# A change to a kernel

A Trainium2 kernel in raw Bass. Each change is traced through the code before it is run; then its result is given, and at the end why.

## The inputs

From the reference program:

~~~python
D_MODEL = 1024
BATCH = 1
SEQ = 512
DEPTH = 1
HEAD_DIM = 64
A_HEADS = 8
A_KV = 2
A_GROUP = A_HEADS // A_KV
A_WINDOW = 128
B_HEADS = 8
B_KV = 2
B_GROUP = B_HEADS // B_KV
CMP_LEN = 32
CMP_STRIDE = 16
CMP_HIDDEN = 256
SLC_LEN = 64
SLC_TOPK = 16
B_WINDOW = 512
Q_BLOCK = 128
REL_BUCKETS = 32
REL_MAX_EXACT = 16
REL_MAX_DIST = 128
PEER_HEADS = 8
PEER_KEYS = 128
PEER_EXPERTS = PEER_KEYS * PEER_KEYS
PEER_QDIM = 256
PEER_HALF = PEER_QDIM // 2
PEER_TOPK = 16
PEER_CHUNK = 128
PLE_DIM = 256
EPS = 1e-6
A_QW = A_HEADS * HEAD_DIM
A_KVW = A_KV * HEAD_DIM
B_QW = B_HEADS * HEAD_DIM
B_KVW = B_KV * HEAD_DIM
IN_SPLIT_SIZES = (A_QW, A_KVW, A_KVW, B_QW, B_KVW, B_KVW, B_KVW, B_KVW, B_KVW, B_KVW, 3 * B_HEADS, 2 * D_MODEL)
IN_COLS = sum(IN_SPLIT_SIZES)
kernel_name = "hybrid_swa_nsa_peer_block"
_drawn_inputs = setup_inputs
def setup_inputs(seed: int = 0) -> dict:
    key = jax.random.key(seed)
    ks = jax.random.split(key, 32)
    f32 = jnp.float32
    def nrm(k, shape, scale):
        return jax.random.normal(k, shape, f32) * scale
    L, D = DEPTH, D_MODEL
    return {
        'x': nrm(ks[0], (BATCH, SEQ, D), 1.0),
        'p': nrm(ks[1], (DEPTH, BATCH, SEQ, PLE_DIM), 1.0),
        'g_mix': 1.0 + nrm(ks[2], (L, D), 0.05),
        'w_in': nrm(ks[3], (L, D, IN_COLS), D ** -0.5),
        'a_sink': nrm(ks[4], (L, A_KV, A_GROUP), 0.5),
        'rel_bias': nrm(ks[5], (REL_BUCKETS, A_HEADS + B_HEADS), 0.5),
        'cmp_pos': nrm(ks[6], (L, CMP_LEN, HEAD_DIM), 0.1),
        'cmp_k_w1': nrm(ks[7], (L, CMP_LEN * HEAD_DIM, CMP_HIDDEN), (CMP_LEN * HEAD_DIM) ** -0.5),
        'cmp_k_w2': nrm(ks[8], (L, CMP_HIDDEN, HEAD_DIM), CMP_HIDDEN ** -0.5),
        'cmp_v_w1': nrm(ks[9], (L, CMP_LEN * HEAD_DIM, CMP_HIDDEN), (CMP_LEN * HEAD_DIM) ** -0.5),
        'cmp_v_w2': nrm(ks[10], (L, CMP_HIDDEN, HEAD_DIM), CMP_HIDDEN ** -0.5),
        'w_up_a': nrm(ks[11], (L, A_QW, D), A_QW ** -0.5),
        'w_up_b': nrm(ks[12], (L, B_QW, D), B_QW ** -0.5),
        'w_o': nrm(ks[13], (L, D, D), D ** -0.5),
        'g_ffn': 1.0 + nrm(ks[14], (L, D), 0.05),
        'peer_wq': nrm(ks[15], (L, D, PEER_HEADS * PEER_QDIM), D ** -0.5),
        'peer_k1': nrm(ks[16], (L, PEER_KEYS, PEER_HALF), PEER_HALF ** -0.5),
        'peer_k2': nrm(ks[17], (L, PEER_KEYS, PEER_HALF), PEER_HALF ** -0.5),
        'peer_u': nrm(ks[18], (L, PEER_EXPERTS, D), D ** -0.5),
        'peer_v': nrm(ks[19], (L, PEER_EXPERTS, D), 0.5),
        'g_ple': 1.0 + nrm(ks[20], (L, D), 0.05),
        'w_ple_gate': nrm(ks[21], (L, D, D), D ** -0.5),
        'w_ple': nrm(ks[22], (L, PLE_DIM, D), PLE_DIM ** -0.5),
        'g_final': 1.0 + nrm(ks[23], (D,), 0.05),
    }
def setup_inputs(seed=0):
    import zlib
    import numpy as np
    out = dict(_drawn_inputs(seed))
    spreads = {}
    factors = {'a_sink': 6.374, 'g_ple': 6.548}
    for name, (base, spread) in spreads.items():
        noise = np.random.default_rng([zlib.crc32(name.encode()), seed]).standard_normal(out[name].shape)
        drawn = base * np.exp(spread * noise) if base else spread * noise
        out[name] = __import__('jax').numpy.asarray(drawn.astype(out[name].dtype))
    for name, factor in factors.items():
        out[name] = (out[name] * factor).astype(out[name].dtype)
    return out
~~~

## The kernel

This version passes the check below. Parts that the changes do not touch are left out, as marked.

~~~python
import math
from contextlib import ExitStack
import numpy as np
import concourse.bass as bass
from concourse import mybir
D = 1024
S = 512
P = 128
TILES = S // P
KC = D // P
HALF = 512
DH = 64
HEADS = 8
GROUPS = 2
REP = HEADS // GROUPS
BUCKETS, MAX_EXACT, MAX_DIST = 32, 16, 128
CMP_LEN, CMP_STRIDE, CMP_HID = 32, 16, 256
NCMP = S // CMP_STRIDE - CMP_LEN // CMP_STRIDE + 1
LPAIR = CMP_LEN // 2
PK = 128
PH = 8
# ... lines 22 to 25 left out
NEG = -1e30
SCALE = DH ** -0.5
RUNS = [(0, 1, 16), (1, 1, 8), (2, 1, 5), (3, 1, 4), (4, 1, 3), (5, 3, 2), (8, 8, 1)]
NCAND = sum(na * nb for _, na, nb in RUNS)
LOW_RUNS = [(0, 1, 0, 8), (1, 1, 0, 4), (2, 2, 0, 2), (4, 4, 0, 1)]
HIGH_RUNS = [(0, 1, 8, 16), (1, 1, 4, 8), (2, 1, 2, 5), (3, 1, 2, 4), (4, 1, 1, 3), (5, 3, 1, 2), (8, 8, 0, 1)]
NLOW = sum(na * (b1 - b0) for _, na, b0, b1 in LOW_RUNS)
ROW_LEN = [nb for _, na, nb in RUNS for _ in range(na)]
ROW_START = [sum(ROW_LEN[:r]) for r in range(TK)]
PICK_ORDER = [h * TK + k for h0, h1, k0 in ((0, 4, 0), (4, 8, 0), (0, 8, 8)) for h in range(h0, h1)
              for k in range(k0, k0 + 8)]
# ... lines 37 to 45 stand in the diff
B_WQ0 = B_UP1 + KC
B_WO1 = B_WQ0 + 2 * PH
B_WQ1 = B_WO1 + KC
NBLK = B_WQ1 + 2 * PH
NPACK = B_UP1 + 2 * PH
RING = 5
SLOTS = 8
NG = 2
DT = (TILES - NG) * P
CHUNKS = PK
# ... lines 56 to 63 left out
HT = 2 * P
# ... lines 65 to 78 left out
def build(nc, a, out):
    f32, i32, u32 = mybir.dt.float32, mybir.dt.int32, mybir.dt.uint32
    ALU, ACT, AX = mybir.AluOpType, mybir.ActivationFunctionType, mybir.AxisListType
    V, T, A, G = nc.vector, nc.tensor, nc.scalar, nc.gpsimd
    ctx = ExitStack()
    with ctx:
        def sb(name, shape, dt=f32):
            return ctx.enter_context(nc.sbuf_tensor(name, shape, dt))
        def sem(name):
            return ctx.enter_context(nc.semaphore(name))
# ... lines 89 to 94 left out
        w2 = small[:, 56:312].rearrange("p (v h d) -> p v h d", v=2, h=2)
# ... lines 96 to 98 left out
        stat = sb("stat", [P, 64])
        dots = sb("dots", [P, NG, COLS])
        wts = sb("wts", [P, NG, COLS])
        relb = sb("relb", [BUCKETS + 1, 2 * HEADS])
        epsc = sb("epsc", [P, 1])
# ... lines 104 to 107 left out
        def place(start, shape, dt=None):
            n = int(np.prod(shape))
            assert start + n <= ARENA, (start, shape)
            v = ar[:, start:start + n]
            if dt is not None:
                v = v.bitcast(dt)
            if len(shape) == 2:
                v = v.rearrange("p (a b) -> p a b", a=shape[0])
            if len(shape) == 3:
                v = v.rearrange("p (a b c) -> p a b c", a=shape[0], b=shape[1])
            return v, start + n
        XS, ODD, SRG = 40960, 45056, 46080
        H2 = 32768
        SL = H2 + 2 * D
        xs, _ = place(XS, [TILES, D])
        ring, _ = place(ODD, [RING, D])
        odd, _ = place(ODD, [D])
        stream, end = place(SRG, [SRING, D])
        assert end == ARENA
        early, _ = place(SL, [TILES, D])
# ... lines 128 to 136 left out
        hT, at = place(at, [KC, S])
# ... lines 138 to 143 left out
        rbias, _ = place(at, [S + P])
        sw, at = place(at, [3, REP, S])
        pts, at = place(at, [4, S])
        gT, at = place(at, [2, 2, GROUPS * NCMP])
        kcT, at = place(at, [NCMP])
        vcs, at = place(at, [GROUPS, DH])
# ... lines 150 to 156 left out
        cm, cme = place(at, [2, LPAIR, GROUPS * NCMP])
        gz, at = place(at, [2, KC, 2 * HT])
        assert cme <= SL and at <= XS
        mixed, _ = place(0, [CHUNKS, DT])
        h2T0, _ = place(0, [KC, HT])
        s12_0, _ = place(2048, [2 * PH, PK])
        s12_1, _ = place(4096, [2 * PH, PK])
        qT, _ = place(8192, [2 * PH, HT])
        scr_0, _ = place(12288, [D])
        gffn, _ = place(13312, [D])
        mT, _ = place(64 * DT, [KC, S])
# ... lines 168 to 199 left out
        assert ra == 120 * DT
        pickT, _ = place(ODD, [4, DT])
        hot1, ha = place(XS, [2, WGRP, P])
        hot2, ha = place(ha, [2, WGRP, P])
        assert ha == XS + NG * D
        wpg, ta = place(0, [KC, D])
        wple, ta = place(ta, [2, D])
        pT, ta = place(ta, [2, S])
        gfin, ta = place(ta, [D])
        tT, ta = place(ta, [2, KC, P])
# ... lines 210 to 216 stand in the diff
        dot_rows = [psum[:, 2 * t:2 * t + 2, :].rearrange("p a b -> p (a b)") for t in range(NG)]
        def chunk_scores(c):
            return ps[6 + c % 2][:, 0:DT]
# ... lines 220 to 225 left out
        rdram = nc.dram_tensor("bias_rows", (2 * HEADS, S + P), f32, kind="Internal").ap()
        xdram = nc.dram_tensor("late_rows", (TILES, P, D), f32, kind="Internal").ap()
        x_loaded = [sem(f"x_loaded{t}") for t in range(TILES)]
        consts_loaded = sem("consts_loaded")
        rel_loaded = sem("rel_loaded")
        mask_row_set = sem("mask_row_set")
        block_loaded = [sem(f"block_loaded{i}") for i in range(RING)]
        wo_block_used = sem("wo_block_used")
        pool_consts_set = sem("pool_consts_set")
# ... lines 235 to 240 stand in the diff
        windows_ready = sem("windows_ready")
        bias_rows_ready = sem("bias_rows_ready")
        bias_rows_out = sem("bias_rows_out")
        bias_rows_stored = sem("bias_rows_stored")
        bias_tiles_loaded = sem("bias_tiles_loaded")
        cmp_hidden_ready = sem("cmp_hidden_ready")
        cmp_gelu_ready = sem("cmp_gelu_ready")
        cmp_made = sem("cmp_made")
        cmp_out = sem("cmp_out")
        scores_ready = sem("scores_ready")
# ... lines 251 to 312 left out
        BATCH = [(n, rh, br) for n in range(TILES) for rh in range(PAIR) for br in range(4)]
        SWA, SLC, WIN, CMP = range(4)
# ... lines 315 to 324 left out
            return q // 2 + 1, (q + 1) // 2
        def stream_used(i):
            return (dense_scores, i + 1) if i < CHUNKS else (values_made, i - CHUNKS + 1)
# ... lines 328 to 337 stand in the diff
                return up_made, b - B_UP0 + 1
            if b < B_UP1:
                return (wo_block_used, b - B_WO0 + 1) if b < B_UP1 - 1 else (wo_ready, 4)
# ... lines 341 to 347 left out
        def packed(b):
# ... lines 349 to 352 left out
            if b < B_WO1:
                return B_UP1 + b - B_WQ0
            if b < B_WQ1:
# ... lines 356 to 361 stand in the diff
        TURN_BANK = (2, 6, 2, 6)
        EMBED = (0, 4, 0, 4)
        block = ctx.enter_context(nc.Block())
        @block.sync
        def _(sp):
            for t in range(TILES):
                sp.dma_start(xs[:, t, :], a["x"][t * P:(t + 1) * P, :]).then_inc(x_loaded[t], 16)
            sp.dma_start(small[:, :], a["small"]).then_inc(consts_loaded, 16)
            sp.dma_start(relb[0:BUCKETS, :], a["rel_bias"]).then_inc(rel_loaded, 16)
            sp.dma_start(hot[:, :], a["hot"]).then_inc(rel_loaded, 16)
            for b in range(NBLK):
# ... lines 373 to 379 stand in the diff
                    for h in range(2 * HEADS):
                        w = 2 * P if h < HEADS else S
                        dst = biasA[:, h, :] if h < HEADS else biasB[:, h - HEADS, :]
                        src = bass.AP(tensor=rdram.tensor, offset=h * (S + P), ap=[[1, P], [1, w]])
                        sp.dma_start(dst, src).then_inc(bias_tiles_loaded, 16)
                if b == B_UP0:
                    sp.wait_ge(heads_out, PAIR * TILES)
                    sp.dma_start(gffn, a["g_ffn"]).then_inc(consts_loaded, 16)
                if b == B_WQ1 + RING - 1:
                    sp.wait_ge(wo_added, 2 * TILES)
                    for t in range(TILES):
                        sp.dma_start(xdram[t, :, :], xs[:, t, :]).then_inc(rows_stashed, 16)
            for i in range(2 * CHUNKS):
                if i < SRING:
                    sp.wait_ge(*used_up(NBLK - 1 - (NBLK - 2 - i) % RING))
# ... lines 395 to 398 left out
                if i == CHUNKS + SRING - 1:
                    sp.wait_ge(mix_made, WG)
                    for t in range(NG):
                        sp.dma_start(xs[:, t, :], xdram[t, :, :]).then_inc(rows_back, 16)
# ... lines 403 to 416 left out
            for t in range(NG, TILES):
                sp.dma_start(xs[:, t, :], xdram[t, :, :]).then_inc(rows_back, 16)
            for o, t in enumerate(ORDER):
                sp.wait_ge(tile_done, o + 1)
                sp.dma_start(out[t * P:(t + 1) * P, :], xs[:, t, :]).then_inc(out_stored, 16)
            sp.wait_ge(out_stored, 16 * TILES)
        @block.gpsimd
        def _(pool):
            G.memset(epsc[:, :], EPS).then_inc(pool_consts_set, 1)
# ... lines 426 to 432 left out
            G.affine_select(out=cmask, in_=cmask, compare_op=ALU.is_ge, fill=NEG, base=-(CMP_LEN - 1),
                            pattern=[[P, TILES], [-CMP_STRIDE, NCMP]], channel_multiplier=1).then_inc(pool_consts_set, 1)
# ... lines 435 to 441 left out
            def gather(n):
# ... lines 443 to 451 left out
                if n == SLOTS - 2:
                    pool.wait_ge(rows_stashed, 16 * TILES)
                    pool.wait_ge(rows_normed, 2 * TILES)
# ... lines 455 to 464 left out
        def _(act):
            nac = [0]
            def after(ins):
                nac[0] += 1
                ins.then_inc(act_step, 1)
                act.wait_ge(act_step, nac[0])
# ... lines 471 to 480 stand in the diff
                A.activation(hT[:, k, :], ps[k][:, :], ACT.Copy, scale=gmix[:, k:k + 1]).then_inc(hT_ready, 1)
            for j in range(11):
# ... lines 483 to 491 stand in the diff
            act.wait_ge(proj_out, 11 + TILES)
# ... lines 493 to 498 stand in the diff
                for q in range(PAIRS[i], PAIRS[i + 1]):
                    if q % 2 == 0:
                        act.wait_ge(probs_turned, q + 1)
                        if q >= 4:
                            act.wait_ge(values_added, q - 3)
                        A.activation(pts[0:rowsn, q % 4, :], ps[5 + q % 2][0:rowsn, :], ACT.Copy).then_inc(turned_out_act, 1)
            for i in range(len(BATCH) + 2):
                if i >= 2:
                    pt_evac(i - 2)
                if i < len(BATCH):
                    n, rh, br = BATCH[i]
                    w = NCMP if br == CMP else P * len(key_tiles(n, br))
                    act.wait_ge(max_ready, i + 1)
                    if br == SWA:
                        A.activation(esk[:, i, :], esk[:, i, :], ACT.Exp)
                    for r in range(REP):
                        last = A.activation(sw[:, i % 3, r, 0:w], sw[:, i % 3, r, 0:w], ACT.Exp,
                                            bias=nm[:, i, r:r + 1], accum_out=den[:, i, r:r + 1])
# ... lines 517 to 523 left out
            for h in range(2):
                for m in range(0, KC, 2):
                    A.activation(gz[:, h, m:m + 2, :], gz[:, h, m:m + 2, :], ACT.Sigmoid).then_inc(gate_sig, 1)
            def peer_norm(t0, t1):
# ... lines 528 to 530 left out
                A.activation(stat[:, 12 + t0:12 + t1], stat[:, 8 + t0:8 + t1], ACT.Sqrt, scale=1.0 / D,
                             bias=epsc[:, :]).then_inc(rms_ready, 1)
            def turned_evac(h2T, h):
                for b in range(4):
                    act.wait_ge(rows_turned, KC + 4 * h + b + 1)
                    A.activation(h2T[:, 2 * b:2 * b + 2, :], ps[4 * h + b].rearrange("p (a b) -> p a b", a=2),
                                 ACT.Copy).then_inc(hT_ready, 1)
# ... lines 538 to 553 left out
            def gate_exp(t):
                act.wait_ge(gate_args_ready, t + 1)
                A.activation(gdif[:, t, :], gdif[:, t, :], ACT.Exp).then_inc(gate_exps_ready, 1)
            def tail_norm(o):
                t = ORDER[o]
                act.wait_ge(sum_out, o + 1)
                A.activation(tjunk, xs[:, t, :], ACT.Square, accum_out=stat[:, 16 + t:17 + t]).then_inc(tail_rms, 1)
                act.wait_ge(tail_rms, 2 * o + 1)
                A.activation(stat[:, 32 + t:33 + t], stat[:, 16 + t:17 + t], ACT.Sqrt, scale=1.0 / D, bias=epsc[:, :]).then_inc(tail_rms, 1)
            def tail_gate(o):
                t = ORDER[o]
                act.wait_ge(tail_rrms, o + 1)
                for c in range(2):
                    act.wait_ge(tail_gate_made, 2 * o + c + 1)
                    A.activation(tsig[:, o % 2, c * HALF:(c + 1) * HALF], ps[TURN_BANK[o] + c], ACT.Sigmoid,
                                 scale=stat[:, 36 + t:37 + t]).then_inc(tail_gate_ready, 1)
            def tail_last_norm(o):
                t = ORDER[o]
                act.wait_ge(tail_added, o + 1)
                A.activation(tjunk, xs[:, t, :], ACT.Square, accum_out=stat[:, 20 + t:21 + t]).then_inc(final_rms, 1)
                act.wait_ge(final_rms, 2 * o + 1)
                A.activation(stat[:, 40 + t:41 + t], stat[:, 20 + t:21 + t], ACT.Sqrt, scale=1.0 / D, bias=epsc[:, :]).then_inc(final_rms, 1)
# ... lines 576 to 583 left out
            def gelu_dots(t):
                act.wait_ge(row_used, COLS * (t + 1))
                A.activation(dots[:, t, :], dots[:, t, :], ACT.Gelu_apprx_tanh).then_inc(gelu_ready, 1)
# ... lines 587 to 603 left out
            def part_hots(g):
                if g >= 2:
                    act.wait_ge(mix_made, g - 1)
                for j in range(WGRP):
                    tok = WGRP * g + j
                    last = A.activation(hot2[:, g % 2, j, :], iota[:, :], ACT.Abs, scale=-1.0,
                                        bias=pickT[:, 1, tok:tok + 1])
                last.then_inc(hot2_apart, 1)
            def gate_hots(g):
                act.wait_ge(hot2_apart, g + 1)
                for j in range(WGRP):
                    tok = WGRP * g + j
                    last = A.activation(hot2[:, g % 2, j, :], hot2[:, g % 2, j, :], ACT.Relu,
                                        scale=pickT[:, 3, tok:tok + 1], bias=pickT[:, 2, tok:tok + 1])
                last.then_inc(hot2_gated, 1)
            for c in range(CHUNKS):
                if c == 8:
                    act.wait_ge(experts_known, 3)
                if c == TURN_AT:
                    act.wait_ge(picks_turned, 2)
                    A.activation(pickT[:, 0:2, :], ps[4].rearrange("p (a b) -> p a b", a=2), ACT.Copy).then_inc(picks_out, 1)
                    A.activation(pickT[:, 2, :], ps[5][:, 0:DT], ACT.Copy).then_inc(picks_out, 1)
                    A.activation(pickT[:, 3, :], ps[5][:, 0:DT], ACT.Copy, scale=-1.0).then_inc(picks_out, 1)
# ... lines 627 to 630 left out
                if 0 <= g + 1 < WG:
                    if g == -1:
                        act.wait_ge(rows_stashed, 16 * TILES)
# ... lines 634 to 658 left out
        def _(dve):
            ndv = [0]
            def after(ins):
                ndv[0] += 1
# ... lines 663 to 668 stand in the diff
            V.memset(rbias[0:HEADS, 2 * P - 1:S + P], NEG).then_inc(bias_rows_out, 1)
            dve.wait_ge(pool_consts_set, 6)
            off = 0
            for a0, na, b0, b1 in LOW_RUNS + HIGH_RUNS:
                for x in range(na):
# ... lines 674 to 683 stand in the diff
                for g in range(GROUPS):
                    src = ps[j % 8][g * DH:(g + 1) * DH, :]
                    for par in range(2):
                        v = bass.AP(tensor=src.tensor, offset=src.offset + par,
                                    ap=[list(src.ap[0]), [2, LPAIR], [CMP_STRIDE, NCMP]])
# ... lines 689 to 699 stand in the diff
                return v.rearrange("p (g r) -> p g r", g=GROUPS)[:, :, 2 * rh:2 * rh + 2]
            def scores(i):
                n, rh, br = BATCH[i]
                if i >= 3:
                    dve.wait_ge(probs_turned, PAIRS[i - 2])
                if br == CMP:
                    dve.wait_ge(scores_ready, 4 * i + 4)
                    src = psum[:, 0:2, 0:2 * NCMP].rearrange("p g (r c) -> p g r c", r=2)
                    mask = cmask[:, n, :].unsqueeze(1).unsqueeze(1).broadcast_to([P, 2, 2, NCMP])
                    dst = sw[:, i % 3, :, 0:NCMP].rearrange("p (g r) c -> p g r c", g=2)
                    V.tensor_tensor(dst, src, mask, ALU.add).then_inc(scores_biased, 4)
                    dve.wait_ge(scores_biased, 4 * i + 4)
                    after(V.tensor_reduce(mx[:, i, :], sw[:, i % 3, :, 0:NCMP], AX.X, ALU.max))
                    V.tensor_scalar(nm[:, i, :], mx[:, i, :], NEG / 10, -1.0, ALU.max, ALU.mult).then_inc(max_ready, 1)
                    return
                w = P * len(key_tiles(n, br))
                for j in range(4):
# ... lines 717 to 719 left out
                    bias = (biasA if br == SWA else biasB)[:, h, w - 1::-1]
                    dve.wait_ge(scores_ready, 4 * i + j + 1)
                    V.tensor_tensor_reduce(out=sw[:, i % 3, u, 0:w], in0=ps[j][:, 0:w], in1=bias,
                                           scale=1.0, scalar=sink[:, h:h + 1] if br == SWA else NEG,
                                           op0=ALU.add, op1=ALU.max, accum_out=mx[:, i, u:u + 1]).then_inc(scores_biased, 1)
                dve.wait_ge(scores_biased, 4 * i + 4)
                ins = V.tensor_scalar(nm[:, i, :], mx[:, i, :], -1.0, None, ALU.mult)
                if br == SWA:
                    after(ins)
                    ins = V.tensor_tensor(by_group(esk[:, i, :]), heads_of(sink, rh), by_group(nm[:, i, :]), ALU.add)
                ins.then_inc(max_ready, 1)
            def row_scales(i):
# ... lines 732 to 736 left out
                if br == SWA:
                    V.reciprocal(scl[:, i, :], den[:, i, :]).then_inc(scale_ready, 1)
# ... lines 739 to 741 left out
                V.tensor_tensor(by_group(scl[:, i, :]), by_group(rcp[:, i, :]),
                                heads_of(gsig[:, n, k * HEADS:(k + 1) * HEADS], rh), ALU.mult).then_inc(scale_ready, 1)
# ... lines 744 to 758 left out
            dve.wait_ge(bias_tiles_loaded, 16 * 2 * HEADS)
            dve.wait_ge(pool_consts_set, 6)
            dve.wait_ge(proj_out, 11 + TILES + 1)
            for i in range(len(BATCH) + 2):
                if 1 <= i <= len(BATCH):
                    row_scales(i - 1)
                if i >= 2:
                    first_two = min(PAIRS[i - 2] + 2, PAIRS[i - 1])
# ... lines 767 to 772 stand in the diff
            def merge(h, m):
                i = KC * h + m
                dve.wait_ge(gate_sig, 4 * h + m // 2 + 1)
                dve.wait_ge(up_made, i + 1)
                after(V.tensor_tensor(gz[:, h, m, :], gz[:, h, m, :], ps[4 + m % 4], ALU.mult))
                V.tensor_tensor(mT[:, m, h * HT:(h + 1) * HT], gz[:, h, m, 0:HT], gz[:, h, m, HT:2 * HT],
                                ALU.add).then_inc(merged, 1)
            def add_mixer(t):
                for c in range(2):
                    dve.wait_ge(wo_ready, 2 * t + c + 1)
# ... lines 783 to 789 stand in the diff
                                           ALU.mult, ALU.mult).then_inc(rows_normed, 1)
            for m in range(KC):
                merge(0, m)
# ... lines 793 to 865 left out
            def split(t):
# ... lines 867 to 870 left out
                V.scalar_tensor_tensor(i2, i1, -float(PK), e, ALU.mult, ALU.add).then_inc(split_ready, 1)
# ... lines 872 to 884 left out
            def tail_scale(o):
                t = ORDER[o]
                dve.wait_ge(tail_rms, 2 * o + 2)
                V.reciprocal(stat[:, 36 + t:37 + t], stat[:, 32 + t:33 + t]).then_inc(tail_rrms, 1)
            def tail_turned(o):
                for c in range(2):
                    dve.wait_ge(tail_turned_pe, 2 * o + c + 1)
                    V.tensor_tensor(tT[:, o % 2, 4 * c:4 * c + 4, :], ps[TURN_BANK[o] + c].rearrange("p (a b) -> p a b", a=4),
                                    gple[:, 4 * c:4 * c + 4].unsqueeze(2).broadcast_to([P, 4, P]), ALU.mult).then_inc(tail_lhs_ready, 1)
            def tail_add(o):
# ... lines 895 to 901 left out
                V.tensor_tensor(xs[:, t, :], xs[:, t, :], tsig[:, o % 2, :], ALU.add).then_inc(tail_added, 1)
            def tail_out(o):
# ... lines 904 to 906 left out
                V.scalar_tensor_tensor(xs[:, t, :], xs[:, t, :], stat[:, 44 + t:45 + t], gfin,
                                       ALU.mult, ALU.mult).then_inc(tile_done, 1)
            def add_dense(t):
                if t == NG:
                    dve.wait_ge(rows_back, 16 * TILES)
# ... lines 912 to 934 left out
            def dot(t, k):
# ... lines 936 to 938 left out
                V.tensor_tensor_reduce(out=row_slot(n), in0=dot_rows[t], in1=row_slot(n),
                                       scale=1.0, scalar=0.0, op0=ALU.mult, op1=ALU.add,
                                       accum_out=dots[:, t, col:col + 1]).then_inc(row_used, 1)
            def weigh(t):
                dve.wait_ge(gelu_ready, t + 1)
                V.tensor_tensor(wts[:, t, :], dots[:, t, :], gate[:, t * COLS:(t + 1) * COLS],
                                ALU.mult).then_inc(weights_ready, 1)
                dve.wait_ge(weights_ready, t + 1)
            early_sum = psum[:, 0:2, :].rearrange("p a b -> p (a b)")
            def sum_early(k):
# ... lines 949 to 952 left out
                if k == 0:
                    V.tensor_scalar(early_sum, row_slot(n), w, None, ALU.mult).then_inc(row_used, 1)
                    return
                V.scalar_tensor_tensor(early_sum, row_slot(n), w, early_sum, ALU.mult, ALU.add).then_inc(row_used, 1)
            def accumulate(t, k):
# ... lines 958 to 962 left out
                if k == k0 + 1:
                    V.tensor_scalar(odd, row, w, None, ALU.mult).then_inc(row_used, 1)
# ... lines 965 to 967 left out
                V.scalar_tensor_tensor(to, row, w, to, ALU.mult, ALU.add).then_inc(row_used, 1)
            def close(t):
# ... lines 970 to 973 left out
                V.tensor_tensor(xs[:, t, :], xs[:, t, :], odd, ALU.add).then_inc(sum_out, 1)
            def apply_mix(g):
# ... lines 976 to 979 left out
                V.tensor_tensor(at, at, mix_bank(g).rearrange("p (j c) -> p c j", j=WGRP)[:, 0:c0, :],
                                ALU.mult).then_inc(mix_applied, 1)
            def apply_late(c):
# ... lines 983 to 987 left out
                V.tensor_tensor(mixed[:, c, 0:late], mixed[:, c, 0:late], late_gelu[:, c % LATE, 0:late],
                                ALU.mult).then_inc(late_applied, 1)
# ... lines 990 to 1041 left out
            dve.wait_ge(rows_stashed, 16 * TILES)
# ... lines 1043 to 1089 left out
        @block.tensor
        def _(pe):
            def arrive(b):
# ... lines 1093 to 1147 stand in the diff
                w = P * len(kts)
                for rr in range(2):
                    r = 2 * rh + rr
# ... lines 1151 to 1153 left out
                    for g in range(GROUPS):
                        half = slice(g * DH, (g + 1) * DH)
                        q = qk[half, r if br == SWA else 5 + r, n * P:(n + 1) * P]
                        if br == CMP:
                            T.matmul(ps[g][:, rr * NCMP:(rr + 1) * NCMP], q, kcT[half, :],
                                     start=True, stop=True).then_inc(scores_ready, 1)
                        else:
                            k = qk[half, {SWA: 4, SLC: 9, WIN: 10}[br], kts[0] * P:kts[0] * P + w]
                            T.matmul(ps[2 * rr + g][:, 0:w], q, k, start=True, stop=True).then_inc(scores_ready, 1)
            def weigh_values(i):
# ... lines 1164 to 1176 left out
                def apply(x):
# ... lines 1178 to 1180 left out
                    for g in range(GROUPS):
# ... lines 1182 to 1187 left out
                        last = T.matmul(ps[7][g * DH:(g + 1) * DH, side:side + HT], val,
# ... lines 1189 to 1194 left out
                if i + 2 < len(BATCH):
                    queries_keys(i + 2)
                    for part in range(4):
                        gate_part(i + 2, part)
                if br == SWA and i:
                    pe.wait_ge(heads_out, i // 4)
                for x in range(len(kts)):
# ... lines 1202 to 1209 stand in the diff
                    arrive(B_MG + m)
                    if m:
                        pe.wait_ge(gate_out, m)
                last = T.matmul(ps[4], blk(B_MG + m)[:, k * P:(k + 1) * P], hT[:, k, :],
                                start=(k == 0), stop=(k == KC - 1))
                if k == KC - 1:
                    last.then_inc(gate_made, 1)
            for i in range(2):
# ... lines 1218 to 1223 stand in the diff
                for m in range(KC):
                    i = KC * h + m
                    b = (B_UP1 if h else B_UP0) + m
                    arrive(b)
                    if i >= 4:
                        pe.wait_ge(merged, i - 3)
                    for j in range(2):
                        for c in range(4):
                            last = T.matmul(ps[4 + m % 4][:, j * HT:(j + 1) * HT],
                                            blk(b)[:, (4 * j + c) * P:(4 * j + c + 1) * P],
# ... lines 1234 to 1248 left out
            def turn(h):
                pe.wait_ge(rows_normed, TILES + 2 * h + 2)
                for b in range(4):
# ... lines 1252 to 1256 left out
                    last.then_inc(rows_turned, 1)
# ... lines 1258 to 1266 left out
            def queries(h, h2T):
                pe.wait_ge(hT_ready, KC + 4 * h + 4)
# ... lines 1269 to 1283 left out
            pe.wait_ge(heads_out, PAIR * TILES)
# ... lines 1285 to 1395 left out
OUT_SHAPE = (1, S, D)
def lay_out(i):
# ... lines 1398 to 1400 left out
    def by_chunk(w, cols):
        return w[:, cols].reshape(KC, P, len(cols)).transpose(1, 0, 2).reshape(P, -1)
    q_a, k_a, v_a, q_b = 0, 512, 640, 768
    k_c, v_c, k_s, v_s, k_w, v_w, b_g, m_g = 1280, 1408, 1536, 1664, 1792, 1920, 2048, 2072
    pair = lambda base, r: np.concatenate([ar(DH) + base + r * DH, ar(DH) + base + (r + REP) * DH])
    run = lambda base: ar(P) + base
    zcols = [pair(q_a, r) for r in range(REP)] + [run(k_a)] + [pair(q_b, r) for r in range(REP)]
    zcols += [run(k_s), run(k_w), run(k_c), run(v_c)]
    blocks = [by_chunk(w_in, c) for c in zcols]
# ... lines 1410 to 1419 stand in the diff
    up = up.reshape(2, GROUPS, REP, DH, D).transpose(0, 2, 1, 3, 4).reshape(2 * HEADS * DH, D)
    blocks += [by_chunk(up, run(m * P)) for m in range(KC)]
    blocks += [f["w_o"][0][k * P:(k + 1) * P] for k in range(KC)]
    blocks += [by_chunk(f["peer_wq"][0], run(j * P)) for j in range(2 * PH)]
    assert len(blocks) == NPACK
    pos = f["cmp_pos"][0].T
    w2 = np.stack([f["cmp_k_w2"][0].reshape(2, P, DH), f["cmp_v_w2"][0].reshape(2, P, DH)])
    small = np.concatenate([
        f["g_mix"][0].reshape(KC, P).T, f["g_ple"][0].reshape(KC, P).T, np.concatenate([pos, pos]),
        np.broadcast_to(f["a_sink"][0].reshape(1, HEADS), (P, HEADS)),
        w2.transpose(2, 0, 1, 3).reshape(P, -1),
        f["peer_k1"][0].T, f["peer_k2"][0].T], axis=1)
# ... lines 1432 to 1461 left out
~~~

## The check

Each version is built for the chip and then run in the instruction-level simulator with its race detector on. The run must end, and the outputs must be finite and agree with the reference within bounds. A version can fail by a data race, a semaphore race, a deadlock, NaN or inf, wrong values, a read of memory that it has not written, or a refusal by the build. The simulator fills memory that was never written with NaN and refuses most reads of bytes that still belong to an earlier tile.

## Change 1, to the kernel above

~~~diff
--- before.py
+++ after.py
@@ -37,9 +37,9 @@
 ZT = 13
 NAT_COLS = 3 * 128 + 24
 NATB = 4
-B_W1 = ZT
-B_NAT = B_W1 + 8
-B_MG = B_NAT + NATB
+B_NAT = ZT
+B_W1 = B_NAT + NATB
+B_MG = B_W1 + 8
 B_UP0 = B_MG + 2 * KC
 B_WO0 = B_UP0 + KC
 B_UP1 = B_WO0 + KC
@@ -210,7 +210,8 @@
         tsig, ta = place(ta, [2, D])
         tjunk, ta = place(ta, [D])
         assert ta <= 68 * DT
-        hot, _ = place(0, [S + P])
+        hot, hot_end = place(cme, [S + P])
+        assert hot_end <= SL
         hot = hot[0:BUCKETS + 1, :]
         psum = ctx.enter_context(nc.psum_tensor("psum", [P, 8, HALF], f32))
         ps = [psum[:, i, :] for i in range(8)]
@@ -235,6 +236,9 @@
         rms_ready = sem("rms_ready")
         rows_normed = sem("rows_normed")
         rows_turned = sem("rows_turned")
+        squares_ready = sem("squares_ready")
+        nat_block_used = sem("nat_block_used")
+        cmp_block_used = sem("cmp_block_used")
         hT_ready = sem("hT_ready")
         proj_ready = sem("proj_ready")
         proj_out = sem("proj_out")
@@ -328,10 +332,11 @@
         def used_up(b):
             if b < ZT:
                 return proj_ready, b + 1
-            if b < B_NAT:
-                return cmp_hidden_ready, 2 * ((b - B_W1) // 4) + 2
+            if b < B_W1:
+                return (nat_block_used, b - B_NAT + 1) if b < B_W1 - 1 else (proj_ready, ZT + TILES)
             if b < B_MG:
-                return proj_ready, ZT + TILES
+                kv, part = divmod(b - B_W1, 4)
+                return (cmp_block_used, 3 * kv + part + 1) if part < 3 else (cmp_hidden_ready, kv + 1)
             if b < B_UP0:
                 return gate_made, b - B_MG + 1
             if b < B_WO0:
@@ -356,6 +361,8 @@
                 return B_WO0 + b - B_WO1
             return B_UP1 + b - B_WQ1
         VALUE_BANK = (6, 4)
+        def hidden(kv, hb):
+            return ps[((1, 2), (7, 5))[kv][hb]][:, 0:GROUPS * NCMP]
         TAIL_W = 20
         FIRST_TAIL = 76
         ORDER = (0, 2, 3, 1)
@@ -373,7 +380,7 @@
                 if b >= RING:
                     sp.wait_ge(*used_up(b - RING))
                 sp.dma_start(ring[:, b % RING, :], a["wpack"][packed(b), :, :]).then_inc(block_loaded[b % RING], 16)
-                if b == 0:
+                if b == RING - 1:
                     sp.wait_ge(bias_rows_out, 1)
                     sp.dma_start(rdram, rbias[0:2 * HEADS, :]).then_inc(bias_rows_stored, 16)
                     sp.wait_ge(bias_rows_stored, 16)
@@ -471,10 +478,19 @@
             act.wait_ge(pool_consts_set, 1)
             def norm_rows(t, col, sq):
                 after(A.activation(sq[t], xs[:, t, :], ACT.Square, accum_out=stat[:, col + t:col + t + 1]))
-            for t in range(TILES):
+            def first_root(t):
+                A.activation(stat[:, 4 + t:5 + t], stat[:, t:t + 1], ACT.Sqrt, scale=1.0 / D,
+                             bias=epsc[:, :]).then_inc(rms_ready, 1)
+            A.activation(stat[:, 63:64], epsc[:, :], ACT.Sqrt)
+            for t in (0, 2):
                 act.wait_ge(x_loaded[t], 16)
                 norm_rows(t, 0, [early[:, i, :] for i in range(TILES)])
-            A.activation(stat[:, 4:8], stat[:, 0:4], ACT.Sqrt, scale=1.0 / D, bias=epsc[:, :]).then_inc(rms_ready, 1)
+                if t == 2:
+                    act.wait_ge(squares_ready, 1)
+                    first_root(1)
+                first_root(t)
+            act.wait_ge(squares_ready, 2)
+            first_root(3)
             act.wait_ge(consts_loaded, 16)
             for k in range(KC):
                 act.wait_ge(rows_turned, k + 1)
@@ -483,9 +499,6 @@
                 act.wait_ge(proj_ready, j + 1)
                 q = j < 4 or 5 <= j < 9
                 A.activation(qk[:, j, :], ps[j % 8], ACT.Copy, scale=SCALE if q else 1.0).then_inc(proj_out, 1)
-            for j in range(4):
-                act.wait_ge(cmp_hidden_ready, j + 1)
-                A.activation(gT[:, j // 2, j % 2, :], ps[1 + j][:, 0:GROUPS * NCMP], ACT.Gelu_apprx_tanh).then_inc(cmp_gelu_ready, 1)
             for t in range(TILES):
                 act.wait_ge(proj_ready, ZT + t + 1)
                 A.activation(vn[:, t, :], ps[(ZT + t) % 8][:, 0:NAT_COLS], ACT.Copy).then_inc(proj_out, 1)
@@ -493,6 +506,11 @@
             for t in range(TILES):
                 last = A.activation(gsig[:, t, :], vn[:, t, 384:408], ACT.Sigmoid)
             last.then_inc(proj_out, 1)
+            for kv in range(2):
+                act.wait_ge(cmp_hidden_ready, kv + 1)
+                for hb in range(2):
+                    last = A.activation(gT[:, kv, hb, :], hidden(kv, hb), ACT.Gelu_apprx_tanh)
+                last.then_inc(cmp_gelu_ready, 1)
             def pt_evac(i):
                 n, rh, br = BATCH[i]
                 rowsn = NCMP if br == CMP else P
@@ -663,6 +681,19 @@
                 ins.then_inc(dve_step, 1)
                 dve.wait_ge(dve_step, ndv[0])
             V.memset(relb[BUCKETS:BUCKETS + 1, :], NEG).then_inc(mask_row_set, 1)
+            def first_square(t):
+                dve.wait_ge(x_loaded[t], 16)
+                V.tensor_tensor_reduce(out=early[:, t, :], in0=xs[:, t, :], in1=xs[:, t, :], scale=1.0, scalar=0.0,
+                                       op0=ALU.mult, op1=ALU.add, accum_out=stat[:, t:t + 1]).then_inc(squares_ready, 1)
+            def first_norm(t):
+                dve.wait_ge(rms_ready, t + 1)
+                after(V.reciprocal(stat[:, 24 + t:25 + t], stat[:, 4 + t:5 + t]))
+                V.tensor_scalar(early[:, t, :], xs[:, t, :], stat[:, 24 + t:25 + t], None, ALU.mult).then_inc(rows_normed, 1)
+            first_square(1)
+            first_norm(0)
+            first_square(3)
+            for t in range(1, TILES):
+                first_norm(t)
             dve.wait_ge(bias_rows_ready, 1)
             V.tensor_copy(rbias[0:2 * HEADS, 0:HALF], ps[6][0:2 * HEADS, :])
             after(V.tensor_copy(rbias[0:2 * HEADS, HALF:S + P], ps[7][0:2 * HEADS, 0:P]))
@@ -674,10 +705,6 @@
                     start = ROW_START[a0 + x]
                     V.tensor_copy(candno[:, off:off + b1 - b0], iota[:, start + b0:start + b1])
                     off += b1 - b0
-            dve.wait_ge(rms_ready, 1)
-            after(V.reciprocal(stat[:, 24:28], stat[:, 4:8]))
-            for t in range(TILES):
-                V.tensor_scalar(early[:, t, :], xs[:, t, :], stat[:, 24 + t:25 + t], None, ALU.mult).then_inc(rows_normed, 1)
             for kv in range(2):
                 j = 11 + kv
                 dve.wait_ge(proj_ready, j + 1)
@@ -689,11 +716,12 @@
                         pos = posT[g * DH:(g + 1) * DH, par:CMP_LEN:2].unsqueeze(2).broadcast_to([DH, LPAIR, NCMP])
                         V.tensor_tensor(cm[par * DH:(par + 1) * DH, kv, :, g * NCMP:(g + 1) * NCMP], v, pos,
                                         ALU.add).then_inc(windows_ready, 1)
-            dve.wait_ge(cmp_made, 1)
-            for g in range(GROUPS):
-                V.tensor_copy(kcT[g * DH:(g + 1) * DH, :], ps[3][0:DH, g * NCMP:(g + 1) * NCMP])
-                last = V.tensor_copy(vcs[0:NCMP, g, :], ps[4][0:NCMP, g * DH:(g + 1) * DH])
-            last.then_inc(cmp_out, 1)
+            def compressed_out():
+                dve.wait_ge(cmp_made, 1)
+                for g in range(GROUPS):
+                    V.tensor_copy(kcT[g * DH:(g + 1) * DH, :], ps[5][0:DH, g * NCMP:(g + 1) * NCMP])
+                    last = V.tensor_copy(vcs[0:NCMP, g, :], ps[6][0:NCMP, g * DH:(g + 1) * DH])
+                last.then_inc(cmp_out, 1)
             def by_group(v):
                 return v.rearrange("p (g r) -> p g r", g=GROUPS)
             def heads_of(v, rh):
@@ -767,6 +795,8 @@
                     pt_evac(i - 2, PAIRS[i - 2], first_two)
                 if i < len(BATCH):
                     scores(i)
+                if i == 1:
+                    compressed_out()
                 if i >= 2:
                     pt_evac(i - 2, first_two, PAIRS[i - 1])
                     heads_evac(i - 2)
@@ -783,7 +813,7 @@
                     V.tensor_tensor(xs[:, t, c * HALF:(c + 1) * HALF], xs[:, t, c * HALF:(c + 1) * HALF],
                                     ps[2 * (t % 2) + c][:, :], ALU.add).then_inc(wo_added, 1)
             def peer_norm(t0, t1):
-                dve.wait_ge(rms_ready, 2 + (t0 > 0))
+                dve.wait_ge(rms_ready, TILES + 1 + (t0 > 0))
                 after(V.reciprocal(stat[:, 28 + t0:28 + t1], stat[:, 12 + t0:12 + t1]))
                 for t in range(t0, t1):
                     V.scalar_tensor_tensor(hn[t], xs[:, t, :], stat[:, 28 + t:29 + t], gffn,
@@ -1093,55 +1123,70 @@
                 pe.wait_ge(block_loaded[b % RING], 16 * (b // RING + 1))
             def blk(b):
                 return ring[:, b % RING, :]
-            pe.wait_ge(rel_loaded, 32)
             pe.wait_ge(pool_consts_set, 6)
-            pe.wait_ge(mask_row_set, 1)
-            T.matmul(ps[6][0:2 * HEADS, :], relb[:, :], hot[:, 0:HALF], start=True, stop=True)
-            T.matmul(ps[7][0:2 * HEADS, 0:P], relb[:, :], hot[:, HALF:S + P], start=True, stop=True).then_inc(bias_rows_ready, 1)
-            pe.wait_ge(bias_rows_out, 1)
-            pe.wait_ge(rows_normed, TILES)
-            for k in range(KC):
-                for t in range(TILES):
+            for t in range(TILES):
+                pe.wait_ge(rows_normed, t + 1)
+                for k in range(KC):
                     last = T.transpose(ps[k][:, t * P:(t + 1) * P], early[:, t, k * P:(k + 1) * P], ident[:, :])
-                last.then_inc(rows_turned, 1)
-            pe.wait_ge(hT_ready, KC)
+                    if t == TILES - 1:
+                        last.then_inc(rows_turned, 1)
             for j in range(ZT):
                 arrive(j)
+                if j == 6:
+                    pe.wait_ge(bias_rows_out, 1)
                 if j >= 8:
                     pe.wait_ge(proj_out, j - 7)
                 for k in range(KC):
+                    if j == 0:
+                        pe.wait_ge(hT_ready, k + 1)
                     last = T.matmul(ps[j % 8], blk(j)[:, k * P:(k + 1) * P], hT[:, k, :],
                                     start=(k == 0), stop=(k == KC - 1))
                 last.then_inc(proj_ready, 1)
+                if j == 0:
+                    pe.wait_ge(rel_loaded, 32)
+                    pe.wait_ge(mask_row_set, 1)
+                    T.matmul(ps[6][0:2 * HEADS, :], relb[:, :], hot[:, 0:HALF], start=True, stop=True)
+                    T.matmul(ps[7][0:2 * HEADS, 0:P], relb[:, :], hot[:, HALF:S + P], start=True,
+                             stop=True).then_inc(bias_rows_ready, 1)
+            pe.wait_ge(proj_out, ZT + TILES - 8)
+            for k in range(KC):
+                if k % 2 == 0:
+                    arrive(B_NAT + k // 2)
+                w = blk(B_NAT + k // 2)[:, (k % 2) * HALF:(k % 2) * HALF + NAT_COLS]
+                for t in range(TILES):
+                    last = T.matmul(ps[(ZT + t) % 8][:, 0:NAT_COLS], hT[:, k, t * P:(t + 1) * P], w,
+                                    start=(k == 0), stop=(k == KC - 1))
+                    if k == KC - 1:
+                        last.then_inc(proj_ready, 1)
+                if k % 2 and k < KC - 1:
+                    last.then_inc(nat_block_used, 1)
             for kv in range(2):
                 pe.wait_ge(windows_ready, 4 * kv + 4)
                 if kv == 0:
                     pe.wait_ge(proj_out, 11)
-                for b in range(4):
-                    arrive(B_W1 + 4 * kv + b)
+                else:
+                    pe.wait_ge(proj_out, 11 + TILES)
+                for l in range(LPAIR):
+                    b = B_W1 + 4 * kv + l // 4
+                    if l % 4 == 0:
+                        arrive(b)
+                    for hb in range(2):
+                        w = blk(b)[:, (l % 4) * CMP_HID + hb * P:(l % 4) * CMP_HID + (hb + 1) * P]
+                        last = T.matmul(hidden(kv, hb), w, cm[:, kv, l, :],
+                                        start=(l == 0), stop=(l == LPAIR - 1))
+                    if l == LPAIR - 1:
+                        last.then_inc(cmp_hidden_ready, 1)
+                    elif l % 4 == 3:
+                        last.then_inc(cmp_block_used, 1)
+            def compress():
+                pe.wait_ge(cmp_gelu_ready, 2)
                 for hb in range(2):
-                    for l in range(LPAIR):
-                        w = blk(B_W1 + 4 * kv + l // 4)[:, (l % 4) * CMP_HID + hb * P:(l % 4) * CMP_HID + (hb + 1) * P]
-                        last = T.matmul(ps[1 + 2 * kv + hb][:, 0:GROUPS * NCMP], w, cm[:, kv, l, :],
-                                        start=(l == 0), stop=(l == LPAIR - 1))
-                    last.then_inc(cmp_hidden_ready, 1)
-            for b in range(NATB):
-                arrive(B_NAT + b)
-            for t in range(TILES):
-                j = ZT + t
-                for k in range(KC):
-                    w = blk(B_NAT + k // 2)[:, (k % 2) * HALF:(k % 2) * HALF + NAT_COLS]
-                    last = T.matmul(ps[j % 8][:, 0:NAT_COLS], hT[:, k, t * P:(t + 1) * P], w,
-                                    start=(k == 0), stop=(k == KC - 1))
-                last.then_inc(proj_ready, 1)
-            pe.wait_ge(cmp_gelu_ready, 4)
-            for hb in range(2):
-                T.matmul(ps[3][0:DH, 0:GROUPS * NCMP], w2[:, 0, hb, :], gT[:, 0, hb, :], start=(hb == 0), stop=(hb == 1))
-            for g in range(GROUPS):
-                for hb in range(2):
-                    last = T.matmul(ps[4][0:NCMP, g * DH:(g + 1) * DH], gT[:, 1, hb, g * NCMP:(g + 1) * NCMP],
-                                    w2[:, 1, hb, :], start=(hb == 0), stop=(hb == 1))
-            last.then_inc(cmp_made, 1)
+                    T.matmul(ps[5][0:DH, 0:GROUPS * NCMP], w2[:, 0, hb, :], gT[:, 0, hb, :], start=(hb == 0), stop=(hb == 1))
+                for g in range(GROUPS):
+                    for hb in range(2):
+                        last = T.matmul(ps[6][0:NCMP, g * DH:(g + 1) * DH], gT[:, 1, hb, g * NCMP:(g + 1) * NCMP],
+                                        w2[:, 1, hb, :], start=(hb == 0), stop=(hb == 1))
+                last.then_inc(cmp_made, 1)
             def queries_keys(i):
                 n, rh, br = BATCH[i]
                 kts = key_tiles(n, br)
@@ -1202,8 +1247,6 @@
                     if x and x + 1 < len(kts):
                         turn(x + 1)
                     apply(x)
-            pe.wait_ge(cmp_out, 1)
-            pe.wait_ge(proj_out, 11 + TILES)
             def gate_part(i, part):
                 m, k = i // 2, 4 * (i % 2) + part
                 if k == 0:
@@ -1218,6 +1261,8 @@
                 queries_keys(i)
                 for part in range(4):
                     gate_part(i, part)
+            compress()
+            pe.wait_ge(cmp_out, 1)
             for i in range(len(BATCH)):
                 weigh_values(i)
             def up(h):
@@ -1410,10 +1455,10 @@
     nat = np.concatenate([run(v_a), run(v_s), run(v_w), ar(3 * HEADS) + b_g])
     wn = np.zeros((P, KC, HALF), np.float32)
     wn[:, :, :NAT_COLS] = by_chunk(w_in, nat).reshape(P, KC, NAT_COLS)
+    blocks += [wn[:, 2 * b:2 * b + 2].reshape(P, D) for b in range(NATB)]
     for w in ("cmp_k_w1", "cmp_v_w1"):
         w1 = f[w][0].reshape(LPAIR, P, CMP_HID)
         blocks += [w1[4 * b:4 * b + 4].transpose(1, 0, 2).reshape(P, D) for b in range(4)]
-    blocks += [wn[:, 2 * b:2 * b + 2].reshape(P, D) for b in range(NATB)]
     for m in range(KC):
         blocks += [by_chunk(w_in, run(m_g + m * P)), by_chunk(w_in, run(m_g + D + m * P))]
     up = np.concatenate([f["w_up_a"][0], f["w_up_b"][0]])
~~~

### Trace

1. Hunks in order.
- Block order: B_NAT=13, B_W1=17, B_MG=25 (was W1 then NAT).
- `hot` moves from arena 0 to `cme`, with an assert against SL.
- New semaphores: `squares_ready`, `nat_block_used`, `cmp_block_used`.
- `used_up` is rewritten for the NAT and W1 blocks.
- `hidden(kv, hb)` names banks (1,2) for kv=0 and (7,5) for kv=1.
- SP stores the bias rows at b=4 instead of b=0.
- ACT: a dummy Sqrt into `stat[:, 63:64]`, squares of tiles 0 and 2, one root per tile.
- ACT: gelu moves behind the `vn` evacuation and the `gsig` sigmoids, two increments instead of four.
- DVE: squares of tiles 1 and 3, per-tile norms ahead of the bias rows; `compressed_out` at i==1 reads banks 5 and 6; the `peer_norm` count changes.
- PE: transposes are t-outer, bias matmuls follow j=0, NAT precedes the compression hidden matmuls, `compress()` moves after the first two query batches, and a wait pair is removed.
- `lay_out` block order.

2. Blocks. `lay_out` appends NAT, then W1, which matches 13..16 and 17..24. Releases: NAT blocks 13, 14, 15 want `nat_block_used` 1, 2, 3, and the increments come at k=1, 3, 5. Block 16 wants `proj_ready` 17, the fourth k=7 increment. W1 parts 0..2 want `3*kv+part+1`, with increments at l=3, 7, 11; part 3 wants `cmp_hidden_ready` kv+1. First, middle and last values all match.

3. `hot` at `cme` overlaps only `gz` by the printed placements, beyond `cm` and below `early`. Its `gz` successor is written after gate matmuls, which PE issues after the bias matmuls. The size of `at` depends on left-out lines, so whether `assert hot_end <= SL` holds cannot be summed; it needs `cme + 640 <= 34816`, and nothing printed contradicts it.

4. First norms. Is the root order 0, 1, 2, 3? ACT does square 0, root 0; square 2, waits `squares_ready` 1, root 1, root 2; waits 2, root 3. DVE does square 1, norm 0 (`rms_ready` 1), square 3, norms 1..3 (2, 3, 4). No cycle. `early[:, 0]` and `early[:, 2]` receive ACT's scratch squares, and DVE overwrites them only after `rms_ready`; ACT's `after` completes each square before its root. `peer_norm` then wants 5 and 6, consistent with four first roots. The dummy Sqrt reads `epsc` after `pool_consts_set` 1. This closes.

5. Transposes and bias. The `rows_turned` increments fall at t=3, one per bank k, and ACT drains `ps[k]` while PE writes the next bank. j=0 waits `hT_ready` 1..8, so all eight banks are free before the bias matmuls into 6 and 7. j=6 waits `bias_rows_out`. DVE reaches the bias copies after its norms, which PE needs first anyway. SP blocks at b=4 with blocks 0..4 issued, and j=0 needs only block 0, so no hang.

6. NAT banks are (13+t)%8 = 5, 6, 7, 0. `proj_out` 9 means j=0..8 have been evacuated, which covers 5, 6, 7 and 0. Four groups are open together but in four different banks, so each `start` touches only its own bank's bits.

7. Hidden matmuls. For kv=0 the banks 1 and 2 last held j=9 and j=10, and `proj_out` 11 covers them. For kv=1 banks 7 and 5 held NAT t=2 and t=0, and `proj_out` 15 covers them. Windows wait 4 and 8, with four increments per kv.

8. Who reads banks 1 and 2 after kv=0? ACT: `last = A.activation(gT[:, kv, hb, :], hidden(kv, hb), ACT.Gelu_apprx_tanh)`. On ACT's queue this sits after the fourth `vn` copy (`proj_out` 15) and the four sigmoids (`proj_out` 16), and signals `cmp_gelu_ready`. Who writes banks 1 and 2 next? After kv=1, PE runs `for i in range(2): queries_keys(i)`. Batch 0 is (0, 0, SWA) and writes `ps[2 * rr + g]`: banks 0 and 1 for rr=0, banks 2 and 3 for rr=1, with `start=True`.

9. Is there a wait between? PE's waits from hidden kv=0 on are `windows_ready` 8, `proj_out` 15 and block arrivals 21..24. `proj_out` 15 is an ACT increment that precedes the gelu on that queue, so it does not imply that the gelu read happened. The block arrivals depend on `proj_ready` and `cmp_block_used`, both PE's own. The wait that used to cover this, `pe.wait_ge(cmp_gelu_ready, 4)`, stood ahead of the query batches; its replacement `pe.wait_ge(cmp_gelu_ready, 2)` is inside `compress()`, called after both batches.

10. Could the three left-out lines in `queries_keys` (1151 to 1153) close it? They are unchanged. For batch 0 nothing downstream of scores can be awaited without a hang, and no `proj_out` value implies the gelu, since even 16 precedes it. The printed lines show no edge from the gelu read to the score matmul. So PE's write of banks 1 and 2 and ACT's read of the kv=0 hidden values are unordered. The Trainium skill's PSUM page says that a TensorE write and a ScalarE read of the same bank and quadrant at once raise a collision, and that PSUM is to be semaphore-guarded by bank and quadrant.

11. The rest. `compress` writes bank 5 (hidden (1,1), covered by gelu 2) and bank 6 (NAT t=1, covered by `proj_out` 15); gate matmuls use bank 4, read by the kv=1 windows, which PE waited for. `cmp_out` is waited before `weigh_values` turns into 5 and 6. DVE's `compressed_out` follows `scores(1)`, and both score batches come before `compress` on PE, so no cycle. Two gelu increments match the wait of 2.

12. Weighing. Deadlock and counting suspicions close; the arena assert stays unsummed. The fault in steps 8 to 10 is an unordered PSUM access in banks 1 and 2 on every schedule, whichever side happens to run first. The forecast is a report from the race detector on the score matmuls of batch 0 against the kv=0 gelu.

Verdict before the run: it fails with a data race (chance of passing: 7 in 100).

### Result

The version failed with a data race.

~~~text
PsumBankConflict: PSUM bank conflict (core 0): PE WRITE(psum) and the earlier Activation READ(psum) both use PSUM bank 1, partitions 0-31, and nothing orders them: the earlier instruction is Activation instruction #35 and engine PE is only synchronized with Activation instructions through #30.
Prior Instruction I-3131 : ACT Activation wait:S[cmp_hidden_ready]>=1 out=[dt.float32@arena_set+29888:[[50176, 128], [1, 62]]] in=[dt.float32@psum_set+512:[[4096, 128], [1, 62]], 0, 1, 0] func=ActivationFunctionType.Gelu_apprx_tanh 
Current Instruction I-8613 :  PE Matmult out=[dt.float32@psum_set+512:[[4096, 128], [1, 128]]] in=[dt.float32@arena_set+3221504:[[50176, 64], [1, 128]], dt.float32@arena_set+3219456:[[50176, 64], [1, 128]]] start_tensor_calc=True stop_tensor_calc=True tile_size=(64, 128) tile_position=(64, 0)  update:S[scores_ready]++1
~~~

## Trying a fix

Step 9 found this fault. Activation #35, which waits `cmp_hidden_ready` 1 and reads bank 1, is the gelu of `hidden(0, 0)`. The PE write is batch 0's score matmul with g=1, rr=0. PE knows ACT only through #30, so `cmp_gelu_ready` 1 must precede the first `queries_keys`.

~~~diff
--- before.py
+++ after.py
@@ -1258,4 +1258,5 @@
                 if k == KC - 1:
                     last.then_inc(gate_made, 1)
+            pe.wait_ge(cmp_gelu_ready, 1)
             for i in range(2):
                 queries_keys(i)
~~~

The first gelu increment sits on the kv=0 activation with hb=1, behind the one with hb=0, so a wait for 1 covers banks 1 and 2. The kv=1 hidden values lie in banks 7 and 5, which the scores do not write. The gelu needs only earlier PE work, so no cycle arises. The count stays two, still awaited in `compress`. The remaining risk is a fault behind this one in left-out lines. Chance of passing: 88 in 100.

The patched version passed the check.

The pass confirms that the wait orders both kv=0 gelu reads ahead of batch 0's scores; the patched version was not run on a chip. The patch cures the fault and keeps the late `compress()`. It orders a little more than the rule asks: the scores of bank 0 (rr=0, g=0) wait too, though only banks 1 and 2 need it. A wait inside `queries_keys`, before the first g=1 matmul, would spare them.

## Why change 1 failed

The deciding rule comes from the Trainium skill's PSUM page: accesses of two engines to one bank and quadrant must be ordered, whichever bytes they touch. Before the change `pe.wait_ge(cmp_gelu_ready, 4)`, ahead of the query batches, protected these banks. A chip can be harmed, by a collision or by gelu reading scores; whether its timing hits that was not run.

The trace in hindsight. The forecast was right, and steps 8 to 10 decided it. Step 3 left `cme + 640 <= 34816` unsummed because of left-out lines; the program was built, so the assert held. Step 10 argued round the left-out lines 1151 to 1153, and the message confirms that they hold no covering wait. The pass of the patched version settles, in the simulator, the doubts over deadlock and counts in steps 2, 4 to 7 and 11.

To carry over. When a PSUM read is moved later on its engine's queue, or the wait that covered it is moved, check for each bank that the next access by another engine is still ordered after the read. A wait, direct or through a third engine, does this if it rests on an increment attached to that read, to a later compute instruction of its engine or to a drain behind it; one that rests on an earlier increment from the same engine does not.
